# A change to a kernel

A Trainium2 kernel in raw Bass for eight cores. Each change is traced through the code before it is run; then its result is given, and at the end why.

## The inputs

From the reference program:

~~~python
D_MODEL = 2048
BATCH = 16
SEQ = 256
DEPTH = 1
DEC_BATCH = 4
DEC_SEQ = 2048
PAST_LEN = 256
GRID_W = 64
ATT_HEAD_DIM = 64
V_HEAD_DIM = 2 * ATT_HEAD_DIM
ATT_WIDTH = D_MODEL // 2
N_ATT_HEADS = ATT_WIDTH // V_HEAD_DIM
QK_WIDTH = N_ATT_HEADS * 2 * ATT_HEAD_DIM
SGU_WIDTH = D_MODEL // 2
SGU_GROUP_DIM = 128
N_SGU_GROUPS = SGU_WIDTH // SGU_GROUP_DIM
CHUNK = 128
MIX_WIDTH = ATT_WIDTH + SGU_WIDTH
IN_WIDTH = 2 * QK_WIDTH + ATT_WIDTH + 2 * SGU_WIDTH
D_FF = 4 * D_MODEL
Q_BLOCK = 128
ROPE_BASE = 10000.0
EPS = 1e-6
kernel_name = "hybrid_diffattn_sgu_dit_step"
def setup_inputs(seed: int = 0) -> dict:
    key = jax.random.key(seed)
    ks = jax.random.split(key, 24)
    f32 = jnp.float32
    nrm = lambda k, s, sc: jax.random.normal(k, s, f32) * sc
    L, D = DEPTH, D_MODEL
    return {
        "x_prompt": nrm(ks[0], (BATCH, SEQ, D), 1.0),
        "x_sample": nrm(ks[1], (DEC_BATCH, DEC_SEQ, D), 1.0),
        "cache_k": nrm(ks[2], (DEC_BATCH, L, PAST_LEN, N_ATT_HEADS, 2, ATT_HEAD_DIM), 1.0),
        "cache_v": nrm(ks[3], (DEC_BATCH, L, PAST_LEN, N_ATT_HEADS, V_HEAD_DIM), 1.0),
        "c": nrm(ks[4], (DEC_BATCH, D), 1.0),
        "c_ctx": nrm(ks[5], (D,), 1.0),
        "w_ada": nrm(ks[6], (L, D, 6 * D), 0.5 * D ** -0.5),
        "b_ada": nrm(ks[7], (L, 6 * D), 0.02),
        "norm1_w": 1.0 + nrm(ks[8], (L, D), 0.02),
        "norm2_w": 1.0 + nrm(ks[9], (L, D), 0.02),
        "w_in": nrm(ks[10], (L, D, IN_WIDTH), D ** -0.5),
        "q_norm_w": 1.0 + nrm(ks[11], (L, ATT_HEAD_DIM), 0.02),
        "k_norm_w": 1.0 + nrm(ks[12], (L, ATT_HEAD_DIM), 0.02),
        "lambda_q1": nrm(ks[13], (L, ATT_HEAD_DIM), 0.1),
        "lambda_k1": nrm(ks[14], (L, ATT_HEAD_DIM), 0.1),
        "lambda_q2": nrm(ks[15], (L, ATT_HEAD_DIM), 0.1),
        "lambda_k2": nrm(ks[16], (L, ATT_HEAD_DIM), 0.1),
        "subln_w": 1.0 + nrm(ks[17], (L, V_HEAD_DIM), 0.02),
        "sgu_norm_w": 1.0 + nrm(ks[18], (L, SGU_WIDTH), 0.02),
        "w_s": nrm(ks[19], (L, N_SGU_GROUPS, CHUNK, CHUNK), CHUNK ** -0.5),
        "b_s": 1.0 + nrm(ks[20], (L, N_SGU_GROUPS, CHUNK), 0.01),
        "w_o": nrm(ks[21], (L, MIX_WIDTH, D), MIX_WIDTH ** -0.5),
        "w_ff1": nrm(ks[22], (L, D, D_FF), D ** -0.5),
        "w_ff2": nrm(ks[23], (L, D_FF, D), D_FF ** -0.5),
    }
~~~

## The kernel

This version passes the check below. Parts that the changes do not touch are left out, as marked.

~~~python
import heapq
import math
from collections import deque
import numpy as np
import concourse.bass as bass
import concourse.mybir as mybir
from concourse.bass_utils import run_bass_kernel_spmd
F32 = mybir.dt.float32
BF16 = mybir.dt.bfloat16
AF = mybir.ActivationFunctionType
ALU = mybir.AluOpType
AX = mybir.AxisListType
D = 2048
NCORES = 8
EPS = 1e-6
LAM_INIT = 0.8 - 0.6 * math.exp(-0.3 * 0)
NTOK = 1536
K = 1024
SB = 16512
SBEND = 229344
NGRAN = 57400
ENGS = ("pe", "act", "dve", "pool", "sp")
# ... lines 23 to 29 stand in the diff
    __slots__ = ("eng", "dma", "sem", "val", "snap")
class Ev:
    __slots__ = ("done", "cbs")
    def __init__(self):
        self.done = False
        self.cbs = []
    def then(self, f):
        if self.done:
            f()
        else:
            self.cbs.append(f)
    def fire(self):
        self.done = True
# ... lines 43 to 45 left out
class Pool:
    def __init__(self, S, items=()):
        self.S = S
        self.free = deque(items)
        self.want = []
        self.held = set()
    def give(self, x):
        for r in self.want:
            if r[0] == "fix" and x in r[2]:
                r[2].discard(x)
                if not r[2]:
                    self.want.remove(r)
                    self.S.wake(r[3], None)
                return
        self.free.append(x)
        self.serve()
    def serve(self):
        while self.free:
            best = None
            for r in self.want:
                if r[0] == "any" and (best is None or r[1] < best[1]):
                    best = r
            if best is None:
                return
            self.want.remove(best)
            self.S.wake(best[3], self.free.popleft())
    def ask(self, th):
        self.S.seq += 1
        self.want.append(("any", (th.prio, self.S.seq), None, th))
        self.serve()
    def ask_fixed(self, th, items):
        missing = set(items)
        for x in items:
            if x in self.free:
                self.free.remove(x)
                missing.discard(x)
        if not missing:
            self.S.wake(th, None)
        else:
            self.want.append(("fix", 0, missing, th))
class Thread:
    __slots__ = ("gen", "prio", "end")
class Sched:
    def __init__(self, nc):
        self.nc = nc
        self.eng = {"pe": nc.tensor, "act": nc.scalar, "dve": nc.vector, "pool": nc.gpsimd, "sp": nc.sync}
# ... lines 92 to 100 left out
        self.bank = [dict() for _ in range(8)]
# ... lines 102 to 105 left out
        self.now = 0.0
# ... lines 107 to 113 left out
        self.rings = {"sp": deque(), "pool": deque()}
# ... lines 115 to 118 left out
    def sbuf(self, name, shape, dt, off):
        h = self.nc.alloc_sbuf_tensor_at(name, list(shape), dt, offset=off)
        a = h[:]
        size = 2 if dt == BF16 else 4
        row = int(np.prod(shape[1:]))
        assert off % 32 == 0 and off + row * size <= SBEND, (name, off)
        self.tens[a.tensor.name] = ("s", off, row, size)
        return a
# ... lines 127 to 136 left out
    def grans(self, ap):
        key = (ap.tensor.name, ap.offset, ap.ap)
        g = self.cache.get(key)
        if g is None:
            kind, off, row, size = self.tens[ap.tensor.name]
# ... lines 142 to 159 left out
    def add(self, eng, fn, reads=(), writes=(), key=None, dr=(), dw=()):
# ... lines 161 to 225 left out
        wl = list(waits.items())
# ... lines 227 to 235 left out
        nd.eng = eng
# ... lines 237 to 263 left out
        for b in banks:
            self.bank[b][eng] = i
# ... lines 266 to 270 left out
    def at(self, dt, f):
        self.seq += 1
        heapq.heappush(self.heap, (self.now + dt, self.seq, f))
    def post(self, eng, cost, emit, lat, mode=None, nbytes=0, prio=None):
        ev = Ev()
        self.seq += 1
        heapq.heappush(self.q[eng], (self.prio if prio is None else prio, self.seq, ev, cost, emit, lat, mode, nbytes))
        self.backlog[eng] += cost
        self.at(0, lambda: self.dispatch(eng))
        return ev
    def dispatch(self, eng):
        if self.busy[eng] or not self.q[eng]:
            return
        _, _, ev, cost, emit, lat, mode, nbytes = heapq.heappop(self.q[eng])
        self.backlog[eng] -= cost
        if mode is not None and mode != self.mode:
            cost += PE_SWITCH
# ... lines 288 to 290 left out
        self.until[eng] = self.now + cost
        def end():
            self.busy[eng] = False
            if nbytes:
                self.transfer(eng, nbytes, ev)
            else:
                self.at(lat, ev.fire)
            self.dispatch(eng)
        self.at(cost, end)
    def transfer(self, ring, nbytes, ev):
        self.dma_advance()
# ... lines 302 to 320 stand in the diff
            self.dma_advance()
            for r in self.rings.values():
# ... lines 323 to 329 stand in the diff
        th = Thread()
        th.gen, th.prio, th.end = gen, prio, Ev()
        self.live += 1
        self.wake(th, None)
        return th.end
    def step(self, th, val):
        while True:
# ... lines 337 to 344 left out
            if y is None:
                continue
            if isinstance(y, Ev):
                if y.done:
                    continue
                y.then(lambda: self.wake(th, None))
                return
            if isinstance(y, Pool):
                y.ask(th)
                return
            if isinstance(y, (int, float)):
                self.at(y, lambda: self.step(th, None))
                return
            if isinstance(y, tuple) and isinstance(y[0], Pool):
                y[0].ask_fixed(th, y[1])
                return
            left = [e for e in y if not e.done]
            if not left:
                continue
            n = [len(left)]
# ... lines 365 to 368 left out
            for e in left:
                e.then(one)
            return
    def run(self):
        while self.heap:
            t, _, f = heapq.heappop(self.heap)
            self.now = t
            f()
        assert self.live == 0, "threads that wait for ever: %d" % self.live
    def pick(self, costs):
        return min(costs, key=lambda e: max(self.until[e], self.now) + self.backlog[e] + costs[e])
    def is_ps(self, ap):
        return self.tens[ap.tensor.name][0] == "p"
    def mm(self, ops, mode="full", cost=None, prio=None):
        def fn(e):
            for o, l, r, st, sp in ops:
                ins = e.matmul(o, lhsT=l, rhs=r, start=st, stop=sp, skip_group_check=True)
            return ins
        if cost is None:
            cost = sum(count(o[2]) / 2.4 + 2.5 for o in ops) * 1.01
        return self.post("pe", cost, lambda: self.add("pe", fn, reads=[x for o in ops for x in (o[1], o[2])],
                                                      writes=[o[0] for o in ops]), LAT["pe"], mode=mode, prio=prio)
    def tr(self, ops, ident):
        def fn(e):
            for o, i in ops:
                ins = e.transpose(o, i, ident)
            return ins
# ... lines 396 to 402 stand in the diff
        if two:
            f = 2 if b16 else 1
        elif ps:
# ... lines 406 to 412 stand in the diff
        return self.post("act", self.cact(count(in_), len(rd) - 1, accum is not None), lambda: self.add(
            "act", lambda e: e.activation(out=out, in_=in_, func=func, bias=bias, scale=scale, **kw),
            reads=rd, writes=[out] + ([accum] if accum is not None else [])), LAT["act"])
    def acts(self, ops, cost, table=()):
        def emit():
            if table:
                self.nc.scalar.preload_act_table_set(table[0])
            for out, in_, func, bias, scale in ops:
                rd = [in_] + [x for x in (bias, scale) if not isinstance(x, float)]
                self.add("act", lambda e: e.activation(out=out, in_=in_, func=func, bias=bias, scale=scale), reads=rd, writes=[out])
            if table:
                self.nc.scalar.preload_act_table_set(table[1])
        return self.post("act", cost, emit, LAT["act"])
    def table(self, name):
# ... lines 427 to 434 stand in the diff
        rd = [a] + [x for x in (s1, s2) if x is not None and not isinstance(x, float)]
        kw = {} if s2 is None else {"op1": op1}
        return self.post("dve", self.cdve((out, a), count(a), scal=len(rd) - 1), lambda: self.add(
# ... lines 438 to 444 stand in the diff
            return self.act(out, a, AF.Identity, bias=bias, scale=scale)
        if bias is None:
            return self.ts(out, a, scale, None, ALU.mult)
        return self.ts(out, a, scale, bias, ALU.mult, ALU.add)
    def stt(self, out, a, s, b, op0, op1, accum=None):
        rd = [a, b] + ([s] if not isinstance(s, float) else [])
        kw = {} if accum is None else {"accum_out": accum}
        return self.post("dve", (140 + count(a)) / 0.96 + (85 if accum is not None else 0), lambda: self.add(
            "dve", lambda e: e.scalar_tensor_tensor(out=out, in0=a, scalar=s, in1=b, op0=op0, op1=op1, **kw),
            reads=rd, writes=[out] + ([accum] if accum is not None else [])), LAT["dve"])
    def copy(self, out, a, eng="any"):
        if eng == "any":
            eng = self.pick({"act": self.cact(count(a)), "dve": self.cdve((out, a), count(a))})
        if eng == "act":
            return self.act(out, a, AF.Copy)
        return self.post("dve", self.cdve((out, a), count(a)), lambda: self.add(
            "dve", lambda e: e.tensor_copy(out=out, in_=a), reads=[a], writes=[out]), LAT["dve"])
    def red(self, out, a):
        return self.post("dve", (140 + count(a)) / 0.96, lambda: self.add(
            "dve", lambda e: e.tensor_reduce(out=out, in_=a, axis=AX.X, op=ALU.add), reads=[a], writes=[out]), LAT["dve"])
    def recip(self, out, a):
        return self.post("dve", 200.0, lambda: self.add("dve", lambda e: e.reciprocal(out=out, in_=a), reads=[a], writes=[out]), LAT["dve"])
    def memset(self, a, v):
        return self.post("dve", (70 + count(a)) / 0.96, lambda: self.add("dve", lambda e: e.memset(a, v), writes=[a]), LAT["dve"])
    def load(self, out, src, key, cast=False, dr=(), prio=None):
        eng = "pool" if cast else "sp"
        nb = 128 * count(src) * 4 if src.ap[0][1] == 128 else 4 * int(np.prod([n for _, n in src.ap]))
        return self.post(eng, 600.0 if cast else 450.0, lambda: self.add(
            eng, lambda e: e.dma_start(out=out, in_=src), writes=[out], key=key, dr=dr), 0, nbytes=nb, prio=prio)
    def store(self, dst, in_, key, dw=(), prio=None):
        nb = 128 * count(in_) * (2 if in_.dtype == BF16 else 4)
        return self.post("sp", 450.0, lambda: self.add(
            "sp", lambda e: e.dma_start(out=dst, in_=in_), reads=[in_], key=key, dw=dw), 0, nbytes=nb, prio=prio)
    def turn(self, out, in_, key, sbuf_src=True, dr=(), prio=None):
        n = count(out)
        return self.post("sp", 300.0 + 1.7 * n, lambda: self.add(
            "sp", lambda e: e.dma_start_transpose(out=out, in_=in_), reads=[in_] if sbuf_src else [], writes=[out], key=key, dr=dr),
            0, nbytes=n * 256 * 2, prio=prio)
    def wait_all_stores(self, keys):
        for k in keys:
            nd = self.nodes[self.dlast[k]]
            if self.known["sp"].get(nd.sem, 0) < nd.val:
                self.nc.sync.wait_ge(self.sems[nd.sem], nd.val)
def count(ap):
    return int(np.prod([n for _, n in ap.ap[1:]]))
def bview(ap, dims):
    return bass.AP(ap.tensor, ap.offset, [list(ap.ap[0])] + [list(d) for d in dims])
# ... lines 492 to 497 left out
def build_program():
    nc = bass.Bass("TRN2", target_bir_lowering=False)
    def din(name, shape):
        return nc.dram_tensor(name, list(shape), F32, kind="ExternalInput").ap()
    def dout(name, shape):
        return nc.dram_tensor(name, list(shape), F32, kind="ExternalOutput").ap()
# ... lines 504 to 507 left out
    bcol = din("bcol", [128, 4, 16, 2]); brow = din("brow", [2, 2, D])
# ... lines 509 to 517 left out
    yp = dout("yp", [512, D]); ys = dout("ys", [1024, D]); sk = dout("sk", [512, 1024]); sv = dout("sv", [512, 1024])
# ... lines 519 to 525 left out
    S = Sched(nc)
    PS = S.psum("ps")
    PSB = PS.bitcast(BF16)
    banks = Pool(S, range(8))
    def bank(j):
        return PS[:, j * 512:(j + 1) * 512]
# ... lines 532 to 534 left out
    def const(name, shape, dt=F32):
        size = int(np.prod(shape[1:])) * (2 if dt == BF16 else 4)
        a = S.sbuf(name, shape, dt, SB + o[0])
        o[0] += (size + 31) // 32 * 32
        return a
    identb = const("identb", [128, 128], BF16)
    scT = const("scT", [128, 16, 32], BF16)
    A1 = const("A1", [128, 16, 2]); S1 = const("S1", [128, 16, 2])
    A2 = const("A2", [128, 16, 2]); S2 = const("S2", [128, 16, 2])
    nw_t = const("nw_t", [128, 2, 16, 2]); bcol_t = const("bcol_t", [128, 4, 16, 2])
# ... lines 545 to 557 stand in the diff
    def hts(kc, tt, n=1):
        if tt < 12:
            return hT[:, kc, tt * 128:(tt + n) * 128]
        return hO[:, kc, (tt - 12) * 128:(tt - 12 + n) * 128]
    wring = [S.sbuf("wr%d" % i, [128, 16, 256], BF16, SB + (94 + 8 * i) * K) for i in range(3)]
    SLOT = 28864
    b0 = SB + 118 * K
    KT, QT, VV = [], [], []
    for i in range(2):
        b = b0 + i * SLOT
        KT.append(S.sbuf("KT%d" % i, [128, 22, 2, 128], BF16, b))
        QT.append(S.sbuf("QT%d" % i, [128, 12, 2, 128], BF16, b + 11264))
        VV.append(S.sbuf("VV%d" % i, [128, 22, 2, 130], BF16, b + 11264 + 6144))
# ... lines 571 to 581 stand in the diff
    ots = Pool(S, [S.sbuf("ot%d" % i, [128, 256], F32, p1 + (13 + i) * K) for i in range(2)])
    on = [S.sbuf("on%d" % i, [128, 256], BF16, p1 + 15 * K + i * 512) for i in range(4)]
    ons = Pool(S, range(4))
    ada = [S.sbuf("ada%d" % i, [128, 16, 512], BF16, b) for i, b in enumerate((SB + 62 * K, SB + 78 * K, b0))]
    adas = Pool(S, range(3))
    xt = [S.sbuf("xt%d" % i, [128, D], F32, b) for i, b in enumerate((p1, p1 + 8 * K, slot1))]
    xts = Pool(S, range(3))
    xn = [S.sbuf("xn%d" % i, [128, D], BF16, slot1 + (8 + 4 * i) * K) for i in range(5)]
    xns = Pool(S, range(5))
    mod0 = S.sbuf("mod0", [128, 512], F32, z1)
    cT_t = S.sbuf("cT_t", [128, 16, 2], F32, z1 + 2048)
    cE_t = S.sbuf("cE_t", [128, 16, 2], F32, z1 + 2048 + 128)
    lam_t = S.sbuf("lam_t", [128, 4, 64], F32, z1 + 2304)
    lam_p = S.sbuf("lam_p", [128, 2, 64], F32, z1 + 3328)
    tab_s = S.sbuf("tab_s", [128, 16, 64], F32, z1 + 4096)
    tab_c = S.sbuf("tab_c", [128, 16, 64], F32, z1 + 8192)
    def evs(n):
        return [Ev() for _ in range(n)]
    def link(op, ev):
        op.then(ev.fire)
        return op
    def rsqrt(out, in_, scale):
        return S.acts([(out, in_, AF.Ln, epsc[:, 0:1], scale), (out, out, AF.Exp, 0.0, -0.5)], 480.0)
    EARLY = 6
    ada_ev, xev, xnev, raw_ev = evs(8), evs(20), evs(20), evs(EARLY)
# ... lines 607 to 611 left out
    def loads0():
        def ada_load(u):
            j = yield adas
            adabuf[u] = j
            link(S.load(flat(ada[j]), wa0[u], "ada%d" % j, cast=True), ada_ev[u])
        def w_load(i):
            link(S.load(flat(wring[i]), wqkv[i], "wr%d" % i, cast=True), W0["qkv"[i]])
        yield from ada_load(0)
        link(S.load(identb, ident, "ident", cast=True), ident_ev)
# ... lines 621 to 630 left out
    def loads1():
        yield link(S.load(cT_t, cT, "cT"), Ev())
        S.memset(epsc, EPS)
        a = S.memset(scT, 0.0)
        yield S.act(cE_t, cT_t, AF.Exp, scale=-1.0)
        yield S.act(cE_t, cE_t, AF.Ln, bias=1.0)
        yield [a, S.act(cE_t, cE_t, AF.Exp, scale=-1.0)]
        yield link(S.tt(scT[:, :, 0:2], cT_t, cE_t, ALU.mult), sc_ev)
    def x_loads():
# ... lines 640 to 646 stand in the diff
        yield [S.load(bcol_t, bcol, "bcol"), S.load(nw_t, nwc, "nwc"), S.load(sel_t, selsum, "sel")]
        const_ev.fire()
        for tt in range(2, EARLY):
            yield from one(tt)
        ops = [S.load(qkw_t, qkw, "qkw"), S.load(lam_t, lamv, "lamv"), S.load(subw, sublnw, "subw"), S.load(sgw, sgunw, "sgw"),
               S.load(tab_c, rcos, "rcos"), S.load(tab_s, rsin, "rsin")]
# ... lines 653 to 660 stand in the diff
        done = []
        for (dst, src, n, w) in ((cosq, tab_c, 8, 0), (cosk, tab_c, 16, 2), (sinq, tab_s, 8, 1), (sink, tab_s, 16, 3)):
            done.append(S.tt(dst, src[:, 0:n, :], qkw_t[:, w:w + 1, :].to_broadcast([128, n, 64]), ALU.mult))
        done.append(S.ts(subw, subw, 1.0 - LAM_INIT, None, ALU.mult))
        yield [S.tt(lam_p[:, j, :], lam_t[:, 2 * j, :], lam_t[:, 2 * j + 1, :], ALU.mult) for j in range(2)]
        st = yield stats
        yield S.red(st[:, 0:2], lam_p)
        yield S.act(st[:, 2:4], st[:, 0:2], AF.Exp)
        yield S.tt(neglam, st[:, 3:4], st[:, 2:3], ALU.subtract)
        yield S.ts(neglam, neglam, -LAM_INIT, None, ALU.add)
        stats.give(st)
        yield done
        tab_ev.fire()
    def ada_mm(W, b, n):
        return S.mm([(b[32 * (kc % 4):32 * (kc % 4) + 32, 0:n], scT[:, kc, :], W[:, kc, :], kc < 4, kc >= 12) for kc in range(16)],
                    mode="col", cost=4 * n * 0.43)
    def ada_cols(mod, b, n, ch, k0, which):
        m = n // 128
        yield S.mm([(b[:, i * 2:i * 2 + 2], mod[:, i * 128:(i + 1) * 128], sel_t, i == 0, i == m - 1) for i in range(m)],
                   mode="f32", cost=110.0 * m)
# ... lines 681 to 683 left out
        if ch == 0:
            yield S.tt(B[:, k0:k0 + m, :], src, bc, ALU.add)
        else:
            yield S.tt(modc[:, 0:m, :], src, bc, ALU.add)
            yield S.stt(A[:, k0:k0 + m, :], modc[:, 0:m, :], 1.0, nw_t[:, which, k0:k0 + m, :], ALU.add, ALU.mult)
    def ada0():
        yield [sc_ev, const_ev]
        for u in range(8):
            yield ada_ev[u]
            j = yield banks
            op = ada_mm(ada[adabuf[u]], bank(j), 512)
            yield op
            adas.give(adabuf[u])
            yield S.copy(mod0, bank(j))
            yield from ada_cols(mod0, bank(j), 512, 1 if u % 2 == 0 else 0, (u // 2) * 4, 0)
# ... lines 699 to 701 left out
    def norm_x(tt):
# ... lines 703 to 705 left out
        st = yield stats
        yield S.act(xn[j], xt[b], AF.Square, accum=st[:, 0:1])
# ... lines 708 to 713 left out
    def early_tile(tt):
# ... lines 715 to 717 left out
        for q in range(2):
            j = yield banks
            yield S.tr([(bank16(j)[:, i * 128:(i + 1) * 128], src[:, (q * 8 + i) * 128:(q * 8 + i + 1) * 128]) for i in range(8)], identb)
            c = S.copy(hT[:, q * 8:q * 8 + 8, tt * 128:(tt + 1) * 128], bank16(j).rearrange("p (k t) -> p k t", k=8))
            c.then(lambda j=j: banks.give(j))
# ... lines 723 to 726 left out
    def early_mod():
        for b in range(4):
            yield [mod_ev[b]] + raw_ev
            ops = []
            for t0, n, r in ((0, 4, 0), (4, EARLY - 4, 1)):
# ... lines 732 to 755 left out
        yield ends
        group_ev[t0].fire()
    KTev = [evs(11) for _ in range(4)]
    QTev = [evs(6) for _ in range(4)]
    VVev = [evs(11) for _ in range(4)]
    proj_end, att_end = evs(4), evs(5)
    chains = {p: [] for p in range(4)}
# ... lines 763 to 823 stand in the diff
        yield ops
# ... lines 825 to 832 stand in the diff
        for t in range(2):
            ops.append(S.load(VV[s][:, 20 + t, :, 0:128], cv[t * 128:(t + 1) * 128, p * 256:(p + 1) * 256].rearrange("p (h d) -> p h d", d=128),
                              "cv%d" % t, cast=True))
        kj = yield krs
        ops.append(S.load(kr[kj].rearrange("p (t n) -> p t n", t=2), ck[:, p * 256:(p + 1) * 256].rearrange("(t p) n -> p t n", p=128),
                          "ck", cast=True))
        yield ops
        VVev[p][10].fire()
        yield S.turn(KT[s][:, 20:22].rearrange("p t h n -> p (t h) n"), kr[kj], "kr%d" % kj)
        krs.give(kj)
        KTev[p][10].fire()
    def spawn_chain(b, kind, t0, p, op):
        g = chain_v(b, t0, p, op) if kind == "v" else chain_qk(b, kind, t0, p, op)
        chains[p].append(S.spawn(g, 22))
    def proj_bank(W, kind, t0, p):
        b = yield banks
        for i in range(2):
            for k0 in range(0, 16, 4):
                op = S.mm([(bank(b)[:, i * 256:(i + 1) * 256], hts(kc, t0 + i), W[:, kc, :], kc == 0, kc == 15) for kc in range(k0, k0 + 4)])
        spawn_chain(b, kind, t0, p, op)
        return op
    w_free = Pool(S)
    v0_end = Ev()
    def proj0():
        first = []
        for b in range(4):
            yield [h_ev[b], W0["q"], W0["k"]]
            if b == 0:
                for t0 in range(0, EARLY, 2):
# ... lines 862 to 864 left out
            for j, k, t0 in first:
                op = S.mm([(bank(j)[:, i * 256:(i + 1) * 256], hts(kc, t0 + i), wring[k][:, kc, :], b == 0 and kc == 0 and i == 0, kc == 15)
# ... lines 867 to 871 left out
        for t0 in range(0, EARLY, 2):
            yield from proj_bank(wring[2], "v", t0, 0)
        for t0 in range(EARLY, 20, 2):
            g = max(x for x in group_ev if x <= t0)
            yield group_ev[g]
            for k, kind in enumerate("qkv"):
                if kind == "q" and t0 >= 12:
                    continue
                op = yield from proj_bank(wring[k], kind, t0, 0)
                if kind == "q" and t0 == 10:
                    op.then(lambda: w_free.give(0))
                if kind == "k" and t0 == 18:
                    op.then(lambda: w_free.give(1))
        op.then(v0_end.fire)
        op.then(proj_end[0].fire)
# ... lines 887 to 891 left out
    def w_loads():
        for p in range(1, 4):
            for k in "kvq":
                j = yield w_free
                wslot[p, k] = j
                link(S.load(flat(wring[j]), wqkv[3 * p + "qkv".index(k)], "wr%d" % j, cast=True), wev[p, k])
    hO_end = Ev()
    def proj(p):
        yield [proj_end[p - 1], att_end[p - 2 if p >= 2 else 4]]
        chains[p].append(S.spawn(cached(p), 21))
        for k in "kvq":
            yield wev[p, k]
            j = wslot[p, k]
            for t0 in range(0, 12 if k == "q" else 20, 2):
                op = yield from proj_bank(wring[j], k, t0, p)
            op.then(lambda j=j: w_free.give(j))
            if p == 3 and k == "v":
                op.then(hO_end.fire)
# ... lines 910 to 926 stand in the diff
            if chunk < 2:
                yield from ada_cols(modl, bank(j), 256, chunk, u * 2, 1)
# ... lines 929 to 937 stand in the diff
    O = [bank(4), bank(5)]
    def finalize(h, q0, op):
        yield op
        st = yield stats
        ot = yield ots
        v = lambda m, i: O[m][:, i * 130:i * 130 + 128]
        c = lambda i: slice(i * 128, (i + 1) * 128)
        yield S.recip(st[:, 0:4].rearrange("p (m t) -> p m t", m=2), bview(PS[:, 4 * 512 + 128:4 * 512 + 129], ((512, 2), (130, 2))))
        a = S.tt(ot.rearrange("p (t d) -> p t d", d=128), bview(O[0], ((130, 2), (1, 128))), bview(st[:, 0:1], ((1, 2), (0, 128))), ALU.mult)
        yield [a, S.ts(st[:, 2:4], st[:, 2:4], neglam[:, 0:1], None, ALU.mult)]
        yield [S.stt(ot[:, c(i)], v(1, i), st[:, 2 + i:3 + i], ot[:, c(i)], ALU.mult, ALU.add) for i in range(2)]
        Otok.give(0)
        j = yield ons
        yield [S.stt(on[j][:, c(i)], ot[:, c(i)], 1.0, ot[:, c(i)], ALU.mult, ALU.mult, accum=st[:, 4 + i:5 + i]) for i in range(2)]
        yield rsqrt(st[:, 6:8], st[:, 4:6], 1.0 / 128)
        yield [S.stt(on[j][:, c(i)], ot[:, c(i)], st[:, 6 + i:7 + i], subw, ALU.mult, ALU.mult) for i in range(2)]
        ots.give(ot)
        stats.give(st)
        t0 = q0 // 128
        yield S.store(attd[t0:t0 + 2, :, h, :].rearrange("t p n -> p t n"), on[j].rearrange("p (t d) -> p t d", d=128), "on%d" % j,
# ... lines 958 to 960 left out
    def attention(p):
        s = p % 2
        yield [att_end[p - 1 if p else 4], proj_end[0], QTev[p][0], tab_ev]
# ... lines 964 to 968 left out
        items = []
        for hh in range(2):
            for q0, keys in [(0, (0, 1)), (256, (2, 3))] + [(512 + 256 * i, range(4, 22)) for i in range(4)]:
                keys = list(keys)
                for i, kt in enumerate(keys):
                    items.append((hh, q0, kt, i == 0, i == len(keys) - 1))
# ... lines 975 to 977 left out
        def av():
            n = 0
            while n < len(items):
# ... lines 981 to 987 left out
                for j, (hh, q0, kt, first, last) in enumerate(its):
# ... lines 989 to 993 left out
                    for m in range(2):
                        for i in range(2):
                            ops.append((O[m][:, i * 130:i * 130 + 129], Pt[pj][:, m, j * 256 + i * 128:j * 256 + (i + 1) * 128],
                                        VV[s][:, kt, hh, 0:129], first and i == 0, last))
# ... lines 998 to 1003 left out
                op.then(lambda pj=pj: Ps.give(pj))
                n += len(its)
        av_end = S.spawn(av(), 9)
        for i0 in range(0, len(items), 4):
            its = items[i0:i0 + 4]
# ... lines 1009 to 1018 left out
            yield S.mm(ops, mode="row", cost=len(its) * 112.0)
            es = [S.act(Pt[pj][:, m, 0:n], PS[:, m * 1024:m * 1024 + n], AF.Exp, scale=0.125) for m in range(2)]
            left = [2]
            def one():
                left[0] -= 1
                if left[0] == 0:
                    Stok.give(0)
            for e in es:
                e.then(one)
            todo.append((its, pj, es))
            if not more[0].done:
# ... lines 1030 to 1034 left out
        att_end[p].fire()
    wg_t = [S.sbuf("wg%d" % i, [128, 16, 512], BF16, SB + (62 + 16 * i) * K) for i in range(2)]
    raw = [S.sbuf("raw%d" % i, [128, 1024], F32, SB + (94 + 4 * ((i + 8) % 12)) * K) for i in range(12)]
    gn = S.sbuf("gn", [128, 12, 1024], BF16, z1 - 24 * K)
    sguT = S.sbuf("sguT", [128, 8, NTOK], BF16, SB + 126 * K)
    wu_t = [S.sbuf("wu%d" % i, [128, 16, 128], BF16, z1 + i * 4 * K) for i in range(3)]
    wus = Pool(S, range(3))
    bs_t = S.sbuf("bs_t", [128, 8, 128], F32, z1 + 12 * K)
    wsb = S.sbuf("wsb", [128, 1024], BF16, p1)
    tms = Pool(S, [S.sbuf("tm%d" % i, [128, 512], F32, p1 + 8 * K + i * 2048) for i in range(3)])
    g1_t = S.sbuf("g1_t", [128, 2, D], BF16, SB + 6 * K)
    g2_t = S.sbuf("g2_t", [128, 2, D], BF16, SB + 6 * K)
    wo_t = [S.sbuf("wo%d" % i, [128, 16, 512], BF16, SB + (62 + 16 * i) * K) for i in range(4)]
    rawd = [evs(2) for _ in range(12)]
    wg_ev, wu_ev, gn_ev, wo_ev = evs(2), evs(8), evs(3), evs(4)
    g_end, gelu_ev, u_end, mix_end, bs_ev, ln_ev = Ev(), Ev(), Ev(), Ev(), Ev(), Ev()
    g1_ev, g2_ev = Ev(), Ev()
    def gate_load(i, g):
        return S.load(g, bass.AP(gsc.tensor, i * 2 * D, [[0, 128], [D, 2], [1, D]]), "g%d" % i, cast=True,
                      dr=[("gsc", i, u) for u in range(8)])
    def gates():
# ... lines 1056 to 1069 stand in the diff
                    op = S.mm([(bank(j), hts(kc, tt), wg_t[nb][:, kc, :], kc == 0, kc == 15) for kc in range(k0, k0 + 4)])
                ends.append(S.spawn(out(j, tt, nb, op), 24))
        yield op
        for i in range(2):
            link(S.load(flat(wo_t[i]), wo[i], "wo%d" % i, cast=True), wo_ev[i])
        yield ends
        g_end.fire()
    def small_loads():
        yield [chains_end(3)]
        for gi in range(3):
            j = yield wus
            wu_go(gi, j)
        ops = [S.load(flat(bs_t), bsb, "bsb")]
        link(gate_load(0, g1_t), g1_ev)
        yield [att_end[3]]
        yield ops + [S.load(wsb, wsT, "wsb", cast=True)]
        bs_ev.fire()
        for gi in range(3, 8):
            j = yield wus
            wu_go(gi, j)
    wubuf = {}
    def wu_go(gi, j):
        wubuf[gi] = j
        link(S.load(flat(wu_t[j]), wu[gi], "wu%d" % j, cast=True), wu_ev[gi])
    def chains_end(p):
        ev = Ev()
        def wait():
            yield proj_end[p]
# ... lines 1098 to 1101 left out
    def g_norm():
        yield [att_end[3]]
        yield S.table(GELU_SET)
        gelu_ev.fire()
        for tb in range(3):
            sts = []
            def part(tt, st):
                yield rawd[tt]
                yield S.act(raw[tt], raw[tt], AF.Gelu_apprx_tanh, accum=st[:, 0:1])
                if S.pick({"act": S.cact(1024, 0, True), "dve": 1300.0}) == "act":
                    yield S.act(gn[:, tt, :], raw[tt], AF.Square, accum=st[:, 2:3])
                else:
                    yield S.stt(gn[:, tt, :], raw[tt], 1.0, raw[tt], ALU.mult, ALU.mult, accum=st[:, 2:3])
                yield S.ts(st[:, 3:4], st[:, 0:1], 1.0 / 1024, None, ALU.mult)
                yield S.tt(st[:, 4:5], st[:, 3:4], st[:, 3:4], ALU.mult)
                yield S.stt(st[:, 5:6], st[:, 2:3], 1.0 / 1024, st[:, 4:5], ALU.mult, ALU.subtract)
# ... lines 1118 to 1127 left out
            def tail(tt, st):
                yield S.ts(gn[:, tt, :], raw[tt], st[:, 3:4], st[:, 6:7], ALU.subtract, ALU.mult)
# ... lines 1130 to 1132 left out
            if tb:
                link(S.load(flat(wo_t[tb + 1]), wo[tb + 1], "wo%d" % (tb + 1), cast=True), wo_ev[tb + 1])
    def units():
        yield [g_end]
        mixes = []
        def u_unit(j, gi, tb, op):
            gu = sguT[:, gi, tb * 512:(tb + 1) * 512]
            yield [op, gn_ev[0], gelu_ev]
            e = S.act(gu, bank(j), AF.Gelu_apprx_tanh)
# ... lines 1142 to 1145 left out
            yield S.mm([(bank(j)[:, i * 128:(i + 1) * 128], gn[:, tb * 4 + i, gi * 128:(gi + 1) * 128], wsb[:, gi * 128:(gi + 1) * 128],
# ... lines 1147 to 1149 left out
            yield S.stt(q4(tm), q4(bank(j)), sgw[:, gi:gi + 1], bview(bs_t[:, gi, :], ((0, 4), (1, 128))), ALU.mult, ALU.add)
            banks.give(j)
            yield S.tt(gu, tm, gu, ALU.mult)
            tms.give(tm)
        for gi in range(8):
            yield wu_ev[gi]
            for tb in range(3):
                j = yield banks
                for k0 in range(0, 16, 4):
                    op = S.mm([(bank(j), wu_t[wubuf[gi]][:, kc, :], hts(kc, tb * 4, 4), kc == 0, kc == 15) for kc in range(k0, k0 + 4)])
                mixes.append(S.spawn(u_unit(j, gi, tb, op), 18))
            op.then(lambda gi=gi: wus.give(wubuf[gi]))
        op.then(u_end.fire)
        op.then(lambda: [atts.give(i) for i in (1, 2)])
        yield mixes
        mix_end.fire()
    xw = [S.sbuf("xw%d" % i, [128, D], F32, z1 - (24 - 8 * i) * K) for i in range(3)]
# ... lines 1167 to 1176 left out
        for tt in range(12):
# ... lines 1178 to 1183 left out
        for tt in range(12):
# ... lines 1185 to 1200 left out
        for tt in range(12):
# ... lines 1202 to 1227 left out
        st = yield stats
        sto = link(S.store(x1d[tt], xw[b], "x1d%d" % b, dw=[("x1", tt)]), x1_ev[tt])
        yield S.act(xm[j], xw[b], AF.Square, accum=st[:, 0:1])
# ... lines 1231 to 1274 left out
        for tt in range(12):
# ... lines 1276 to 1337 left out
    for tt in range(20):
        S.spawn(norm_x(tt), 20)
    for tt in range(EARLY):
        S.spawn(early_tile(tt), 6)
    S.spawn(early_mod(), 5)
    for t0, n in ((6, 2), (8, 4), (12, 4), (16, 4)):
# ... lines 1344 to 1365 left out
    S.wait_all_stores([k for k in S.dlast if k[0] == "y" or k[:2] == "sk"])
# ... lines 1367 to 1453 left out
~~~

## The check

Each version is built for the chip and then run in the instruction-level simulator with its race detector on. The run must end, and the outputs must be finite and agree with the reference within bounds. A version can fail by a data race, a semaphore race, a deadlock, NaN or inf, wrong values, a read of memory that it has not written, or a refusal by the build. The simulator fills memory that was never written with NaN and refuses most reads of bytes that still belong to an earlier tile.

## Change 1, to the kernel above

~~~diff
--- before.py
+++ after.py
@@ -23,7 +23,9 @@
 LN_SET = "natural_log_exp_and_others"
 GELU_SET = "gelu_apprx_tanh_and_others"
 PE_SWITCH = 100.0
-DMA_RATE = 335.0
+DMA_RATE = 315.0
+RING_SHARE = {"sp": 0.3, "pool": 0.7}
+ADA_SLACK = 2000.0
 DMA_LAT = 1900.0
 LAT = {"pe": 330.0, "act": 200.0, "dve": 150.0, "pool": 200.0}
 class Node:
@@ -302,19 +304,17 @@
         self.rings[ring].append([float(nbytes), ev])
         self.dma_plan()
     def dma_advance(self):
-        act = [r for r in self.rings.values() if r]
-        if act:
-            done = (self.now - self.dma_t) * DMA_RATE / len(act)
-            for r in act:
-                r[0][0] -= done
+        act = [k for k, r in self.rings.items() if r]
+        for k in act:
+            self.rings[k][0][0] -= (self.now - self.dma_t) * DMA_RATE * (1.0 if len(act) == 1 else RING_SHARE[k])
         self.dma_t = self.now
     def dma_plan(self):
-        act = [r for r in self.rings.values() if r]
+        act = [k for k, r in self.rings.items() if r]
         if not act:
             return
         self.dma_ver += 1
         ver = self.dma_ver
-        left = min(r[0][0] for r in act)
+        left = min(self.rings[k][0][0] / (1.0 if len(act) == 1 else RING_SHARE[k]) for k in act)
         def tick():
             if ver != self.dma_ver:
                 return
@@ -323,7 +323,7 @@
                 if r and r[0][0] <= 1.0:
                     self.at(DMA_LAT, r.popleft()[1].fire)
             self.dma_plan()
-        self.at(max(left, 0.0) * len(act) / DMA_RATE, tick)
+        self.at(max(left, 0.0) / DMA_RATE, tick)
     def wake(self, th, val):
         self.at(0, lambda: self.step(th, val))
     def spawn(self, gen, prio):
@@ -396,7 +396,7 @@
         return self.post("pe", 57.0 * len(ops), lambda: self.add("pe", fn, reads=[o[1] for o in ops] + [ident],
                                                                  writes=[o[0] for o in ops]), LAT["pe"], mode="full")
     def cact(self, n, aps=0, accum=False):
-        return 100 + 0.833 * n + 93 * aps + (190 if accum else 0)
+        return (170 if n > 64 else 205) + 0.833 * n + 93 * aps + (190 if accum else 0)
     def cdve(self, aps, n, two=False, scal=0, accum=False):
         b16 = all(a.dtype == BF16 for a in aps)
         ps = any(self.is_ps(a) for a in aps)
@@ -406,7 +406,7 @@
             f = 2 if b16 else 1
         else:
             f = 2 if scal or not b16 else 4
-        return (140 + n / f) / 0.96 + (85 if accum else 0)
+        return (140 + n / f + (120 if ps and scal else 0)) / 0.96 + (85 if accum else 0)
     def act(self, out, in_, func, bias=0.0, scale=1.0, accum=None):
         rd = [in_] + [x for x in (bias, scale) if not isinstance(x, float)]
         kw = {} if accum is None else {"accum_out": accum}
@@ -427,8 +427,8 @@
         return self.post("act", 1300.0, lambda: self.nc.scalar.preload_act_table_set(name), 0.0)
     def tt(self, out, a, b, op, eng="dve"):
         if eng == "any":
-            eng = self.pick({"dve": self.cdve((out, a, b), count(a), two=True), "pool": 150 + 2.1 * count(a)})
-        cost = self.cdve((out, a, b), count(a), two=True) if eng == "dve" else 150 + 2.1 * count(a)
+            eng = self.pick({"dve": self.cdve((out, a, b), count(a), two=True), "pool": 150 + 2.5 * count(a)})
+        cost = self.cdve((out, a, b), count(a), two=True) if eng == "dve" else 150 + 2.5 * count(a)
         return self.post(eng, cost, lambda: self.add(eng, lambda e: e.tensor_tensor(out=out, in0=a, in1=b, op=op),
                                                      reads=[a, b], writes=[out]), LAT[eng])
     def ts(self, out, a, s1, s2, op0, op1=ALU.bypass):
@@ -438,7 +438,11 @@
             "dve", lambda e: e.tensor_scalar(out=out, in0=a, scalar1=s1, scalar2=s2, op0=op0, **kw), reads=rd, writes=[out]), LAT["dve"])
     def affine(self, out, a, scale, bias):
         n = count(a)
-        e = self.pick({"act": self.cact(n, 2 if bias is not None else 1), "dve": self.cdve((out, a), n, scal=2)})
+        e = self.pick({"act": self.cact(n, 2 if bias is not None and scale is not None else 1), "dve": self.cdve((out, a), n, scal=2)})
+        if scale is None:
+            if e == "act":
+                return self.act(out, a, AF.Identity, bias=bias)
+            return self.ts(out, a, bias, None, ALU.add)
         if e == "act":
             if bias is None:
                 return self.act(out, a, AF.Copy, scale=scale)
@@ -545,13 +549,13 @@
     sel_t = const("sel_t", [128, 2]); subw = const("subw", [128, 128]); sgw = const("sgw", [128, 8])
     qkw_t = const("qkw_t", [128, 4, 64])
     neglam = const("neglam", [128, 1]); epsc = const("epsc", [128, 1])
+    brws = [const("brw0", [2, 256]), S.sbuf("brw1", [2, 256], F32, SB + 13 * K)]
     stats = Pool(S, [const("st%d" % i, [128, 8]) for i in range(24)])
     modc = const("modc", [128, 4, 2])
     assert o[0] <= 6 * K, o[0]
     cosq = S.sbuf("cosq", [128, 8, 64], BF16, SB + 6 * K); sinq = S.sbuf("sinq", [128, 8, 64], BF16, SB + 7 * K)
     cosk = S.sbuf("cosk", [128, 16, 64], BF16, SB + 8 * K); sink = S.sbuf("sink", [128, 16, 64], BF16, SB + 10 * K)
     gst = S.sbuf("gst", [2, 256], F32, SB + 12 * K)
-    brw = S.sbuf("brw", [2, 256], F32, SB + 13 * K)
     hT = S.sbuf("hT", [128, 16, NTOK], BF16, SB + 14 * K)
     h2T = hT
     hO = S.sbuf("hO", [128, 16, 1024], BF16, SB + 62 * K)
@@ -571,11 +575,11 @@
     slot1 = b0 + SLOT
     z1 = b0 + 2 * SLOT
     p1 = z1 + 16 * K
-    t1s = Pool(S, [S.sbuf("t1%d" % i, [128, 512], F32, z1 + i * 2048) for i in range(2)])
-    t2s = Pool(S, [S.sbuf("t2%d" % i, [128, 512], F32, z1 + 4096 + i * 2048) for i in range(2)])
-    zns = Pool(S, [S.sbuf("zn%d" % i, [128, 512], BF16, z1 + 8192 + i * 1024) for i in range(2)])
-    kr = [S.sbuf("kr%d" % i, [128, 512], BF16, z1 + 10240 + i * 1024) for i in range(6)]
-    krs = Pool(S, range(6))
+    sqs = Pool(S, [S.sbuf("sq%d" % i, [128, 512], F32, z1 + i * 2048) for i in range(2)])
+    t1s = Pool(S, [S.sbuf("t1", [128, 512], F32, z1 + 4096)])
+    t2s = Pool(S, [S.sbuf("t2", [128, 512], F32, z1 + 6144)])
+    kr = [S.sbuf("kr%d" % i, [128, 512], BF16, z1 + 8192 + i * 1024) for i in range(8)]
+    krs = Pool(S, range(8))
     Pt = [S.sbuf("P%d" % i, [128, 2, 1024], BF16, p1 + i * 4096) for i in range(3)]
     Ps = Pool(S)
     modl = S.sbuf("modl", [128, 256], F32, p1 + 12 * K)
@@ -640,7 +644,7 @@
         def one(tt):
             j = yield xts
             xbuf[tt] = j
-            q = tt in (EARLY, EARLY + 1)
+            q = tt >= EARLY
             link(S.load(xt[j], xrows(tt), "x%s%d" % ("q" if q else "", j), cast=q), xev[tt])
         for tt in range(2):
             yield from one(tt)
@@ -653,8 +657,6 @@
         S.spawn(tables(ops), 28)
         yield adabuf_ev
         for tt in range(EARLY, 20):
-            if tt == EARLY + 2:
-                yield ada_ev[7]
             yield from one(tt)
     def tables(ops):
         yield ops
@@ -763,61 +765,65 @@
     att_end[4].fire()
     def chain_qk(b, kind, t0, p, op):
         s = p % 2
-        z = bank(b)
         g8 = lambda a: a.rearrange("p (g d) -> p g d", d=64)
         yield op
-        t1 = yield t1s
+        z = bank(b)
+        sq = yield sqs
         st = yield stats
-        yield S.act(t1, z, AF.Square)
-        yield S.red(st, g8(t1))
+        yield S.act(sq, z, AF.Square)
+        yield S.red(st, g8(sq))
         yield rsqrt(st, st, 1.0 / 64)
         rb = bview(st, ((1, 8), (0, 64)))
         if t0 < 4:
-            yield S.tt(g8(t1), g8(z), rb, ALU.mult)
+            yield S.tt(g8(sq), g8(z), rb, ALU.mult)
             banks.give(b)
             stats.give(st)
             kj = yield krs
             wi = 0 if kind == "q" else 2
-            ops = [S.tt(g8(kr[kj]), g8(t1), bview(qkw_t[:, wi, :], ((0, 8), (1, 64))), ALU.mult)]
+            ops = [S.tt(g8(kr[kj]), g8(sq), bview(qkw_t[:, wi, :], ((0, 8), (1, 64))), ALU.mult)]
             if kind == "k":
                 kf = yield t2s
                 for hf in range(2):
                     ops.append(S.tt(bview(kf[:, hf * 16:hf * 16 + 1], ((64, 8), (32, 2), (1, 16))),
-                                    bview(t1[:, hf * 32:hf * 32 + 1], ((64, 8), (16, 2), (1, 16))),
+                                    bview(sq[:, hf * 32:hf * 32 + 1], ((64, 8), (16, 2), (1, 16))),
                                     bview(qkw_t[:, wi, hf * 32:hf * 32 + 1], ((0, 8), (16, 2), (1, 16))), ALU.mult))
             yield ops
-            t1s.give(t1)
+            sqs.give(sq)
             if kind == "k":
                 S.store(sk[t0 * 128:(t0 + 2) * 128, p * 256:(p + 1) * 256].rearrange("(t p) n -> p t n", p=128),
-                        kf.rearrange("p (t n) -> p t n", t=2), "sk" + kf.tensor.name).then(lambda: t2s.give(kf))
+                        kf.rearrange("p (t n) -> p t n", t=2), "sk").then(lambda: t2s.give(kf))
         else:
-            zn = yield zns
-            yield S.tt(g8(zn), g8(z), rb, ALU.mult)
+            sqs.give(sq)
+            kj = yield krs
+            yield S.tt(g8(kr[kj]), g8(z), rb, ALU.mult)
             banks.give(b)
             stats.give(st)
-            t2 = yield t2s
-            ct, sn = (cosq, sinq) if kind == "q" else (cosk, sink)
-            ti = t0 - 4
-            ops = [S.tt(bview(t1, ((256, 2), (64, 4), (1, 64))), bview(zn, ((256, 2), (64, 4), (1, 64))),
-                        bview(ct[:, ti, :], ((64, 2), (0, 4), (1, 64))), ALU.mult)]
-            d3 = ((256, 2), (64, 4), (1, 32))
-            for hf in range(2):
-                ops.append(S.tt(bview(t2[:, hf * 32:hf * 32 + 1], d3), bview(zn[:, 32 - hf * 32:33 - hf * 32], d3),
-                                bview(sn[:, ti, hf * 32:hf * 32 + 1], ((64, 2), (0, 4), (1, 32))), ALU.mult))
-            yield ops
-            zns.give(zn)
-            kj = yield krs
-            yield S.tt(kr[kj], t1, t2, ALU.add, eng="any")
-            t1s.give(t1)
-            t2s.give(t2)
+            yield S.spawn(rope(kr[kj], kind, t0 - 4), 23)
         dst = QT[s] if kind == "q" else KT[s]
         yield S.turn(dst[:, t0:t0 + 2].rearrange("p t h n -> p (t h) n"), kr[kj], "kr%d" % kj)
         krs.give(kj)
         (QTev if kind == "q" else KTev)[p][t0 // 2].fire()
+    def rope(zn, kind, ti):
+        t1 = yield t1s
+        t2 = yield t2s
+        ct, sn = (cosq, sinq) if kind == "q" else (cosk, sink)
+        ops = [S.tt(bview(t1, ((256, 2), (64, 4), (1, 64))), bview(zn, ((256, 2), (64, 4), (1, 64))),
+                    bview(ct[:, ti, :], ((64, 2), (0, 4), (1, 64))), ALU.mult)]
+        d3 = ((256, 2), (64, 4), (1, 32))
+        for hf in range(2):
+            ops.append(S.tt(bview(t2[:, hf * 32:hf * 32 + 1], d3), bview(zn[:, 32 - hf * 32:33 - hf * 32], d3),
+                            bview(sn[:, ti, hf * 32:hf * 32 + 1], ((64, 2), (0, 4), (1, 32))), ALU.mult))
+        yield ops
+        yield S.tt(zn, t1, t2, ALU.add, eng="any")
+        t1s.give(t1)
+        t2s.give(t2)
     def chain_v(b, t0, p, op):
         s = p % 2
         yield op
-        ops = [S.copy(VV[s][:, t0:t0 + 2, :, 0:128], bank(b).rearrange("p (t h d) -> p t h d", t=2, h=2))]
+        dst = VV[s][:, t0:t0 + 2, :, 0:128]
+        v4 = lambda a: a.rearrange("p (t h d) -> p t h d", t=2, h=2)
+        sv_rows = sv[t0 * 128:(t0 + 2) * 128, p * 256:(p + 1) * 256].rearrange("(t p) n -> p t n", p=128) if t0 < 4 else None
+        ops = [S.copy(dst, v4(bank(b)))]
         if t0 < 4:
             vf = yield t2s
             ops.append(S.copy(vf, bank(b)))
@@ -825,8 +831,7 @@
         banks.give(b)
         VVev[p][t0 // 2].fire()
         if t0 < 4:
-            S.store(sv[t0 * 128:(t0 + 2) * 128, p * 256:(p + 1) * 256].rearrange("(t p) n -> p t n", p=128),
-                    vf.rearrange("p (t n) -> p t n", t=2), "sk" + vf.tensor.name).then(lambda: t2s.give(vf))
+            S.store(sv_rows, vf.rearrange("p (t n) -> p t n", t=2), "sk").then(lambda: t2s.give(vf))
     def cached(p):
         s = p % 2
         ops = [S.memset(VV[s][:, :, :, 128:130], 1.0)]
@@ -910,17 +915,21 @@
         op.then(proj_end[p].fire)
     ada_end = Ev()
     def ada1():
+        def rows_load(i):
+            chunk, u = divmod(i, 8)
+            if 2 <= chunk < 4:
+                return S.load(brws[i % 2], brow[chunk - 2, :, u * 256:(u + 1) * 256], "brw%d" % (i % 2))
         yield v0_end
         nxt = S.load(flat(wring[2]), wa1[0], "wr2", cast=True)
+        rows = None
         for i in range(32):
             chunk, u = divmod(i, 8)
             ld = nxt
-            rows = None
-            if chunk >= 2:
-                rows = S.load(brw, brow[chunk - 2, :, u * 256:(u + 1) * 256], "brw")
             yield ld
+            yield ADA_SLACK
             j = yield banks
             yield ada_mm(wring[2], bank(j), 256)
+            nrows = rows_load(i + 1)
             if i < 31:
                 nxt = S.load(flat(wring[2]), wa1[i + 1], "wr2", cast=True)
             yield S.copy(modl, bank(j)[:, 0:256])
@@ -929,9 +938,10 @@
                 banks.give(j)
             else:
                 yield [rows, S.mm([(bank(j)[0:2, 0:256], sel_t, modl, True, True)], mode="f32", cost=450.0)]
-                yield S.tt(gst, bank(j)[0:2, 0:256], brw, ALU.add)
+                yield S.tt(gst, bank(j)[0:2, 0:256], brws[i % 2], ALU.add)
                 banks.give(j)
                 yield S.store(gsc[chunk - 2, :, u * 256:(u + 1) * 256], gst, "gst", dw=[("gsc", chunk - 2, u)])
+            rows = nrows
         ada_end.fire()
     att_ev = [evs(8) for _ in range(6)]
     Stok, Otok = Pool(S, [0]), Pool(S, [0])
@@ -1056,14 +1066,16 @@
         yield hO_end
         for i in range(2):
             link(S.load(flat(wg_t[i]), wg[i], "wg%d" % i, cast=True), wg_ev[i])
-        yield [proj_end[3], att_end[2], ada_end] + wg_ev
+        yield [proj_end[3], att_end[2]] + wg_ev
         def out(j, tt, nb, op):
             yield op
             yield S.copy(raw[tt][:, nb * 512:(nb + 1) * 512], bank(j))
             banks.give(j)
             rawd[tt][nb].fire()
         ends = []
-        for tt in range(12):
+        for tt in (0, 1, 2, 3, 4, 5, 6, 7, 10, 11, 8, 9):
+            if tt == 8:
+                yield ada_end
             for nb in range(2):
                 j = yield banks
                 for k0 in range(0, 16, 4):
~~~

### Trace

1. The diff, in order.
- Constants, `dma_advance`, `dma_plan`, `cact`, `cdve`, `tt`: cost model of the Python scheduler, which sets emission order.
- `affine`: new branch for `scale is None`.
- `brws`: `brw0` [2,256] F32 becomes a const; `brw1` takes SB+13K, where `brw` was.
- z1 scratch: `sq0/1`, one `t1`, one `t2`, eight `kr`; `zns` removed.
- `x_loads`: tiles 6 to 19 load on the pool queue under keys `xq0..2`; `yield ada_ev[7]` removed.
- `chain_qk`, `rope`: square in `sq`, normalised values in `kr[kj]`, rope result back into it; store key "sk".
- `chain_v`: store key "sk".
- `ada1`: bias rows prefetched into `brws[i % 2]`, condition `2 <= chunk < 4`.
- `gates`: tile order 0..7,10,11,8,9; `ada_end` awaited at `tt == 8`.

2. Scheduler constants. `left` is now bytes over share, the tick falls at `left / DMA_RATE`, and `dma_advance` subtracts time × rate × share, so the head ring reaches zero and `r[0][0] <= 1.0` pops it. `yield ADA_SLACK` is a float, taken by `isinstance(y, (int, float))`. Semaphore waits come from `add`, whose body (lines 161 to 270) is mostly left out; it receives `reads`, `writes`, `key`, `dr`, `dw`.

3. `affine`. No printed call passes `scale=None`. The branch itself uses `Identity` with a pointer bias or `ts` with `ALU.add`, both with their operands listed in `rd`.

4. Const space: does `assert o[0] <= 6 * K` hold? Bytes per partition, rounded to 32:
- identb 256, scT 16×32×2 = 1024, total 1280.
- A1, S1, A2, S2: 4×128 = 512, total 1792.
- nw_t 256, bcol_t 512, total 2560.
- sel_t 32, subw 512, sgw 32, total 3136.
- qkw_t 4×64×4 = 1024, total 4160.
- neglam 32, epsc 32, total 4224.
- brw0 256×4 = 1024, total 5248.
- 24 stats × 32 = 768, total 6016; modc 32, total 6048.

The limit is 6144, so 96 bytes remain. The starting value of `o` stands in lines 532 to 534, left out. `brw1` spans SB+13K to SB+14K and ends where `hT` begins.

5. z1 layout. sq0 0–2048, sq1 2048–4096, t1 4096–6144, t2 6144–8192, kr 8192 + 8×1024 = 16384 = p1. No overlap among them and none into `Pt`. Early aliases: mod0, cT_t, cE_t, lam_t, lam_p lie under sq0/sq1, tab_s (4096–8192) under t1/t2, tab_c (8192–12288) under kr0..3. Before the change these same bytes were under t1s, t2s, zns and kr0..1. Is `tab_c` overwritten before `tables` reads it? The first kr write now lands at z1+8192 rather than z1+10240; both are inside tab_c (8192–12288), whose readers are the `cosq`/`cosk` products. No gate between those and the first chain stands on the printed lines. What is printed: `sbuf` records each tensor by offset and `grans` resolves accesses to those offsets, so aliased accesses are tracked by offset.

6. x loads. `load(..., cast=True)` goes to "pool", F32 into F32 `xt[j]`, a plain SWDGE copy. The key carries "q" and the buffer index, so each buffer has one semaphore per queue and one DMA in flight, since `yield xts` must return j first. The removed wait on `ada_ev[7]` was for bandwidth: xt lies at p1, p1+8K and slot1; ada lies at SB+62K, SB+78K and b0 to b0+16K, below slot1 = b0+28864. They are disjoint.

7. `chain_qk`, t0 ≥ 4. ACT squares bank b into `sq`; DVE reduces to `st` [128,8]; `sqs.give(sq)` follows the yielded reduce and rsqrt. `kr[kj]` (bf16, 512 wide as `zn` was) receives z × rb with one PSUM input. `rope` reads it three times into t1 and both halves of t2 (hf=0 writes columns 0..31 of each 64 from 32..63, hf=1 the reverse), `yield ops`, then adds t1+t2 into `kr[kj]`. The add has SBUF operands only, legal on pool. It declares `writes=[out]` after three declared reads, and `turn` declares the read of `kr[kj]`. The values equal the earlier ones. For t0 < 4, `sq` replaces `t1` line for line.

8. Pool deadlock with a single t1 and t2? `rope` holds t1 and asks for t2. t2 is held by another rope (impossible, it would need t1), by `kf` or by `vf`. The k chain with t0=0 holds sq and kj when it asks for t2; `rope` needs neither sq nor a new kr and returns t2. `chain_v` holds its bank and waits for t2; the holders need no bank. `kf` and `vf` come back through `.then(lambda: t2s.give(...))`. kr holders never wait for sq or a bank. No cycle forms, so `assert self.live == 0` holds on these lines.

9. Key "sk": can two DMAs in flight share its semaphore? The Trainium skill, "DMA: Bandwidth & Descriptors", warns that with two DMAs in flight on one semaphore the later one's increments can satisfy the earlier wait. Both users store from the single `t2`. Per p: kf t0=0, kf t0=2, vf t0=0, vf t0=2. Each store reads t2 after an engine write of t2, and that write follows the previous store's declared read, so it waits for 16, 32, 48 in turn. The next DMA issues only after the previous one completed. `k[:2] == "sk"` still selects the key for the final wait.

10. `ada1` by hand. i=0: `rows_load(1)` gives None. i=15: `rows_load(16)`, chunk 2, u=0, into brws[0]; `rows = nrows` at the trip's end. i=16: loads 17 into brws[1], yields `rows`, reads brws[0]. i=17: loads 18 into brws[0], whose reader, the yielded `tt` of trip 16, is already emitted. i=24: `brow[1, :, 0:256]`, brws[0]. i=31: `rows_load(32)` has chunk 4, None; reads brws[1], loaded at trip 30. `rows` is None only for chunk < 2, where it is not yielded. Each buffer has its own key, and reader parity matches writer parity.

11. `gates`: which raw tiles touch `wring[2]`? wring[2] spans SB+110K–118K. raw[i] starts at 94 + 4×((i+8)%12): raw0 126K, raw3 138K–142K, raw4 94K, raw7 106K–110K, raw8 110K, raw9 114K, raw10 118K, raw11 122K. Only raw8 and raw9 overlap it, and both come after `yield ada_end`. raw4..7 cover wring0/1, finished at `proj_end[3]`. raw0..3, 10, 11 cover 118K–142K, inside KT/QT/VV slot 0 (118K to about 146K), released by `att_end[2]`, still awaited. `ada1` needs only a bank, and each `out` thread returns its bank, so `ada_end` arrives.

12. Did other stages lean on the removed `ada_end` wait? `g_end` still follows it, so `units` does too. `g_norm` writes `gn` at z1−24K and does not touch modl, gst or brws. `small_loads` issues `gate_load(0, g1_t)` after `chains_end(3)` with `dr` on gsc, and that line never waited on `gates`. Its timing against trips 16 to 23 of `ada1` can shift with ADA_SLACK: 32 × 2 µs in all. `g1_t` spans SB+6K–14K and so covers `gst` and `brw1`. If that load were emitted while `ada1` still ran, it would clash with them or read gsc early. `ada1` starts at `v0_end`, three projection passes before `chains_end(3)`; the rest of `chains_end` (1098 to 1101) is left out, so the margin cannot be computed.

13. Weighing. No fault is certain on the printed lines. Space closes with 96 bytes. The shared "sk" semaphore is the riskiest new access, closed by the single-item `t2s` pool and the tracked rewrite of t2. The raw8/raw9 alias is closed by `yield ada_end`. The open risks are the emission order of `gate_load` against a slower `ada1`, and semaphore values under the new schedule. The forecast is a pass.

Verdict before the run: it passes the check (chance of passing: 70 in 100).

### Result

The version read memory that it had not written, or went out of bounds.

~~~text
RuntimeError: Attempt to read data for sbuf tensor brw1_58 (id: 21) accessed memory that's potentially conflicting with
  - g1_t_164 (line 122, 
~~~

## Trying a fix

Step 12 named this clash. `brw1_58` (id 21) is the bias row at SB+13K; `g1_t_164` spans SB+6K to SB+14K. "line 122", belonging to `g1_t`, is where the message is cut. `small_loads` must await `ada_end` before `gate_load`.

~~~diff
--- before.py
+++ after.py
@@ -1093,4 +1093,5 @@
             wu_go(gi, j)
         ops = [S.load(flat(bs_t), bsb, "bsb")]
+        yield ada_end
         link(gate_load(0, g1_t), g1_ev)
         yield [att_end[3]]
~~~

`ada_end` fires after the last yielded read of `brws[1]` and the last yielded `gsc` store, so the load of `g1_t` is emitted after both. `ada1` needs nothing that `small_loads` supplies, and `units` already waits for `g_end`, hence for `ada_end`, so no cycle appears. Space is unchanged. The remaining risk is a second fault hidden by the first, such as an alias in the left-out later stages; it weighs less than the closed fault. Chance of passing: 79 in 100.

The patched version passed the check.

The pass confirms that the order after `ada_end` removes the reported clash and that no second fault showed in this check; the patched version was not run on a chip. It cures the fault and keeps the change. The inline `yield ada_end` can also hold back the `wsb` load and `bs_ev`, although `wsb` does not overlap `ada1`'s buffers. Spawning only the gate load as its own thread would spare them. The `wu` loads for gi 3 to 7 need buffers that `units` returns only after `g_end`, so they came after `ada_end` already.

## Why change 1 failed

The rule comes from the code and the message: aliased bytes may be taken over only once the old tensor's last read of what they hold is emitted. Access tracking orders the accesses emitted but cannot restore contents. The earlier kernel had the same unguarded load over `brw`; likely only its schedule ended `ada1` in time. A chip would be harmed too (not run): the add would read bf16 gate bytes as F32 biases.

The trace in hindsight. Step 12 reached the pair, then left it with "the margin cannot be computed". Step 13, though it listed that emission order as an open risk, wrongly ranked the shared "sk" semaphore as the riskiest new access and forecast a pass.

The printed diff argued against that. `gates` drops `ada_end` from `yield [proj_end[3], att_end[2]] + wg_ev` and reorders tiles to postpone the wait until `tt == 8`, which helps only if `ada1` can still be running once the other awaited events have fired. `chains_end` starts at `yield proj_end[p]`, so nothing printed puts the gate load after `ada1` either. Step 11 read the reorder for `raw8` and `raw9` alone.

Step 12's "trips 16 to 23" is too narrow: that range covers the `gsc` rows the load reads, while `gst` is in use through trip 31 and `brw1` is loaded on even trips 16 to 30 and read on odd trips 17 to 31. The byte sums of steps 4, 5 and 11 recount correctly.

To carry over. When a change delays a thread, or postpones a wait on its end event, in a kernel with hand-placed SBUF aliases, list every later tensor that overlaps the thread's buffers and find a wait on that event, or on one that can fire only after it, before its first write. An alias without such a wait, or one on an event that fires after the thread's last use of that buffer, is held only by the schedule that the change has just moved.
